# A change to a kernel

A Trainium2 kernel in raw Bass. Each change is traced through the code before it is run; then its result is given, and at the end why.

## The inputs

From the reference program:

~~~python
D_MODEL = 1024
BATCH = 1
SEQ = 256
DEPTH = 1
GROUP_HEADS = 4
HEAD_DIM = 64
GROUP_WIDTH = GROUP_HEADS * HEAD_DIM
N_GROUPS = 4
D_MIX = N_GROUPS * GROUP_WIDTH
IN_SIZES = (GROUP_WIDTH, GROUP_WIDTH, GROUP_WIDTH, GROUP_WIDTH, GROUP_HEADS, GROUP_HEADS, GROUP_WIDTH, GROUP_WIDTH, GROUP_WIDTH, GROUP_WIDTH, GROUP_WIDTH, GROUP_WIDTH, GROUP_WIDTH, GROUP_WIDTH, GROUP_WIDTH, GROUP_WIDTH)
N_IN = sum(IN_SIZES)
MLSTM_F_OFFSET = 4 * GROUP_WIDTH + GROUP_HEADS
MLSTM_CHUNK = 64
HGRN_CHUNK = 64
SCONV_WIDTH = 3
MOBA_BLOCK = 256
MOBA_TOPK = 3
MOBA_QCHUNK = 32
REL_BUCKETS = 32
REL_MAX_DIST = 128
N_MEM = 256
CROSS_HEADS = 4
CROSS_HEAD_DIM = 128
CROSS_WIDTH = CROSS_HEADS * CROSS_HEAD_DIM
D_FF = 2816
FFN_CONV_WIDTH = 3
RMS_EPS = 1e-6
NEG_BIG = -1e30
FOX_HEADS = 8
NSA_HEADS = 8
NSA_GROUPS = 2
NSA_HPG = NSA_HEADS // NSA_GROUPS
BRANCH_WIDTH = 512
N_BRANCH = 2
N_NSA_BRANCH = 3
ROPE_DIM = HEAD_DIM // 4
ROPE_THETA = 500000.0
Q_BLOCK = 128
CMP_LEN = 32
def setup_inputs(seed=0):
    out = dict(first_inputs(seed))
    for name, value in second_inputs(seed + 1).items():
        if name != "x":
            out[name + "_2"] = value
    return out
def setup_inputs(seed=0):
    import zlib
    import numpy as np
    out = dict(_drawn_inputs(seed))
    spreads = {}
    factors = {'mlstm_norm': 3.443,
     'hgrn_norm': 3.324,
     'ffn_conv_b': 8.0,
     'norm_mix_2': 8.0,
     'fox_f_bias_2': 64.0,
     'nsa_cmp_pos_2': 8.0,
     'norm_ffn_2': 8.0,
     'peer_u_2': 2.932,
     'norm_final_2': 8.122}
    for name, (base, spread) in spreads.items():
        noise = np.random.default_rng([zlib.crc32(name.encode()), seed]).standard_normal(out[name].shape)
        drawn = base * np.exp(spread * noise) if base else spread * noise
        out[name] = jnp.asarray(drawn.astype(out[name].dtype))
    for name, factor in factors.items():
        out[name] = (out[name] * factor).astype(out[name].dtype)
    return out
~~~

## The kernel

This version passes the check below. Parts that the changes do not touch are left out, as marked.

~~~python
from contextlib import ExitStack
import numpy as np
import concourse.bass as bass
from concourse import mybir
P = 128
T = 256
NT = T // P
DM = 1024
KC = DM // P
PC = 1024
NR = 4
NB = 4
HD = 64
# ... lines 14 to 17 left out
NCMP = 15
NKEY = 128
PH = 8
TOPK = 16
# ... lines 22 to 35 left out
R1 = [("mv", O_MV), ("hi", O_HI), ("av", O_AV), ("mo", O_MO), ("hg", O_HG)]
# ... lines 37 to 44 left out
for _name, _w in [("ident", 128), ("iota", 128), ("maskR", 2 * 256), ("maskT", 256), ("oh", 512), ("lvl", 8 * 128),
                  ("reset", 512), ("cosq", 256), ("sinq", 256), ("rot", 128), ("cosc", 30), ("sinc", 30),
                  ("iota16", 16), ("maskC", 2 * NCMP), ("valid", 2)]:
# ... lines 48 to 52 left out
for _name, _w in [("b1", 18), ("bi", 1), ("bf", 1), ("g_mix", 8), ("g_mem", 8), ("g_cross", 8), ("g_ffn", 8),
                  ("g_mix2", 8), ("g_ffn2", 8), ("sconv", 6), ("lb", 2), ("fconv", 66), ("fb", 22), ("foxb", 1), ("rel", 4), ("w2k", 128), ("w2v", 64), ("wg1", 64), ("wg2", 256), ("pos", 64)]:
# ... lines 55 to 57 left out
def slots():
# ... lines 59 to 65 left out
    s += [("cw1", j) for j in range(2)]
    s += [("merge", i) for i in range(8)]
# ... lines 68 to 85 left out
def att_units(kind):
# ... lines 87 to 90 left out
    if kind == "cmp":
        return [(kind, t, list(range(4 * g, 4 * g + 4)), NCMP) for t in range(2) for g in range(2)]
# ... lines 93 to 96 left out
ATT3 = att_units("fox") + att_units("cmp") + att_units("slc") + att_units("win")
UNITS = ATT1 + ATT2 + ATT3
# ... lines 99 to 108 left out
def jobs():
    out = []
    n = {}
    def job(name, sem):
        n[sem] = n.get(sem, 0) + 1
        out.append((name, sem, n[sem]))
    def attention(units, u0):
# ... lines 116 to 121 stand in the diff
                job(("turn", u0 + i - 1), "att_turned")
            if i >= 2:
                job(("pv", u0 + i - 2), "att_out")
    def norm(k):
        for c in range(4):
# ... lines 127 to 176 left out
            job(("ngT",), "ng_ready")
    job(("kc",), "t2_copied")
    job(("vc",), "t2_copied")
    for i in range(2):
        job(("fv", i), "r2_copied")
# ... lines 182 to 192 stand in the diff
    for i in range(4):
        job(("mT", i), "mT_ready")
    norm(5)
    for i in range(8):
        job(("pq", i), "pq_copied")
# ... lines 198 to 207 left out
def build(nc, a):
    with ExitStack() as ctx:
        sems = {}
        def S(name):
            if name not in sems:
                sems[name] = ctx.enter_context(nc.semaphore(name))
            return sems[name]
        BASE = -(-nc.sbuf_base // 32) * 32
        def sb(name, at, n, dt=F32):
            return nc.alloc_sbuf_tensor_at("sb_" + name, [P, n], dt, offset=BASE + 4 * at)[:]
        small = sb("small", 0, 160)
        wide = max(-(-NCOLS // 8) * 8, 3 * T)
        columns = sb("cols", 160, wide)
        cols = columns[:, 0:NCOLS]
        at = 160 + wide
        fixc = sb("fixc", at, 256)
        at += 256
# ... lines 225 to 230 stand in the diff
        at += 2 * KC * T
        gwh, gwl = sb("gwh", at, 320, F32R), sb("gwl", at + 320, 320, F32R)
        at += 640
        early = sb("early", at - 640, 2 * T).rearrange("p (b t) -> p b t", b=2)
        AREA_AT = at
        AREA = (nc.sbuf_usable_end - BASE) // 32 * 8 - AREA_AT
        area = sb("area", AREA_AT, AREA)
# ... lines 238 to 247 left out
        def K(name, lo=0, n=None):
            at, w = CONST[name]
            if at < 256:
                return fixc[:, at + lo:at + (w if n is None else lo + n)]
            at -= 256
            return const[:, at + lo:at + (w if n is None else lo + n)]
        def C(name, lo=0, n=1):
            at, _ = COLS[name]
            return cols[:, at + lo:at + lo + n]
        ident = K("ident")
# ... lines 258 to 267 left out
        def split(name, pl, n):
            at = AREA_AT + pl.at
            pl.take(2 * n)
            return sb(name + "h", at, n, F32R), sb(name + "l", at + n, n, F32R)
# ... lines 272 to 276 left out
        RR = {"hi": r1[:, 0], "av": r1[:, 1], "mo": r1[:, 2], "hg": r1[:, 3]}
# ... lines 278 to 308 left out
        kw = pl.take(2 * 16 * 2 * NCMP).rearrange("p (j l n g) -> p j l n g", j=2, l=16, n=NCMP)
        kwh, kwl = (z.rearrange("p (j l n) -> p j l n", j=2, l=16) for z in split("kw", pl, 2 * 16 * 2 * NCMP))
# ... lines 311 to 315 left out
        cb = pl.take(6 * T).rearrange("p (k t) -> p k t", k=6)
        sel8 = pl.take(8 * T).rearrange("p (h t) -> p h t", h=8)
        chid = pl.take(64).rearrange("p (j n) -> p j n", j=2)
        ckc = pl.take(96).rearrange("p (k n) -> p k n", k=3)
        cvr = pl.take(128).rearrange("p (g d) -> p g d", g=2)
# ... lines 321 to 326 stand in the diff
        keys = pl.take(16 * NKEY).rearrange("p (k n) -> p k n", k=16)
        ps = pl.take(NT * 16 * NKEY).rearrange("p (t k n) -> p t k n", t=NT, k=16)
        top = pl.take(16 * TOPK).rearrange("p (k n) -> p k n", k=16)
        topi = pl.take(16 * TOPK).rearrange("p (k n) -> p k n", k=16)
        best = pl.take(PH * TOPK).rearrange("p (h n) -> p h n", h=PH)
        besti = pl.take(PH * TOPK).rearrange("p (h n) -> p h n", h=PH)
        part = pl.take(2 * PH * TOPK).rearrange("p (k h n) -> p k h n", k=2, h=PH)
# ... lines 334 to 359 left out
        bank_ready = [S(f"bank{b}_ready") for b in range(NB)]
        def got(eng, name):
            n = JOB[name]
            eng.wait_ge(bank_ready[n % NB], n // NB + 1)
            return ring[:, n % NB, :]
        def stepper(eng, chain):
            counts = {}
            def link(ins, name=chain):
                counts[name] = counts.get(name, 0) + 1
                ins.then_inc(S(name), 1)
                eng.wait_ge(S(name), counts[name])
# ... lines 371 to 399 left out
        def _(pe):
            mm = nc.tensor.matmul
            def bank(name):
                n = JOB[name]
                if n >= NB:
                    _, sem, value = JOBS[n - NB]
                    pe.wait_ge(S(sem), value)
                return ring[:, n % NB, :]
            def done(ins, name):
                ins.then_inc(bank_ready[JOB[name] % NB], 1)
# ... lines 410 to 414 left out
            def piece(key, k):
                q = 2 * SLOT_AT[key] + k
                pe.wait_ge(S("lo_ready"), q + 1)
                return q, q % NR
            def mm3(out, w, x, first, last, q=0):
                ins = mm(out, w[0], x[0], start=first, stop=False)
                if q > 0:
                    ins.then_inc(S("piece_free"), 1)
                mm(out, w[0], x[1], start=False, stop=False)
                return mm(out, w[1], x[0], start=False, stop=last)
            def part(b, f):
                return f(hi[:, b, :]), f(lo[:, b, :])
# ... lines 427 to 436 left out
            def proj_fresh(name, key, k):
                b = bank(name).rearrange("p (k t) -> p k t", k=2)
                q, r = piece(key, 0)
                for c in range(KC):
# ... lines 441 to 444 left out
                    if c == 0 and q > 0:
                        ins.then_inc(S("piece_free"), 1)
# ... lines 447 to 465 left out
            def proj_R(name, key):
                b = bank(name).rearrange("p (t n) -> p t n", t=2)
                (q0, r0), (q1, r1_) = piece(key, 0), piece(key, 1)
                for t in range(NT):
                    tok = slice(t * P, (t + 1) * P)
                    for c in range(KC):
                        k = c % 4
                        q = q0 if (t, c) == (0, 0) else q1 if (t, c) == (1, 4) else 0
                        ins = mm3(b[:, t, :], (XH[:, c, tok], XL[:, c, tok]),
                                  part(r0 if c < 4 else r1_, lambda z: z[:, k * 256:(k + 1) * 256]),
                                  c == 0, c == KC - 1, q)
                done(ins, name)
            def proj_acc(use, keys, src):
                last = 2 * len(keys) - 1
                def products(c, q, r, t, free):
                    for n in range(2):
                        tok = slice(t * P, (t + 1) * P)
                        ins = mm3(acc[:, t, n, :], (src[0][:, c, tok], src[1][:, c, tok]),
                                  part(r, lambda z: z[:, n * 512:(n + 1) * 512]), c == 0, c == last,
                                  q if free and n == 0 else 0)
                    return ins
                for i, key in enumerate(keys[:-1]):
                    if use == 3:
                        pe.wait_ge(S("ffn_hidden"), 2 * i + 2)
                    for k in range(2):
                        q, r = piece(key, k)
# ... lines 492 to 497 left out
                held = [piece(keys[-1], k) for k in range(2)]
# ... lines 499 to 502 left out
            def merge_half(j, t):
                if t == 0 and j >= 4:
                    pe.wait_ge(S("merge_gated"), j - 3)
                b = acc[:, j % 4 // 2, j % 2, t * 256:(t + 1) * 256]
                tok = slice(t * P, (t + 1) * P)
                (q0, r0), (q1, r1_) = piece(("merge", j), 0), piece(("merge", j), 1)
                for c in range(KC):
                    k = c % 4
                    q = q0 if (t, c) == (0, 0) else q1 if (t, c) == (1, 4) else 0
                    ins = mm3(b, (XH[:, c, tok], XL[:, c, tok]),
                              part(r0 if c < 4 else r1_, lambda z: z[:, k * 256:(k + 1) * 256]),
                              c == 0, c == KC - 1, q)
                if t:
                    ins.then_inc(S("merge_done"), 1)
            def gate_T(out, w, lo, n):
                for c in range(KC):
                    ins = mm3(out, (w[0][:, c, lo:lo + n], w[1][:, c, lo:lo + n]), (XH[:, c, :], XL[:, c, :]),
                              c == 0, c == KC - 1)
                return ins
            def rows_to_T(name, src, c0, n=2):
                b = bank(name).rearrange("p (c t) -> p c t", c=2)
                for ci in range(n):
                    for t in range(NT):
                        ins = nc.tensor.transpose(b[:, ci, t * P:(t + 1) * P],
                                                  src[:, t, (c0 + ci) * P:(c0 + ci + 1) * P], ident)
                done(ins, name)
            def score(u):
                kind, t, heads, n = UNITS[u]
                if kind == "cmp":
                    pe.wait_ge(S("roped_all"), 1)
                    pe.wait_ge(S("cmpk_ready"), 1)
                b = bank(("score", u))
                tok = slice(t * P, (t + 1) * P)
                for i in EVEN_ODD[len(heads)]:
# ... lines 537 to 540 left out
                    r = slice((h % 2) * HD, (h % 2) * HD + HD)
                    if kind == "moba":
                        ins = mm(o, TT["aq"][r, h // 2, tok], TT["ak"][r, h // 2, 0:n], start=True, stop=True)
                    elif kind == "cross":
                        ins = mm(o, cqT[:, h, tok], ckT[:, h, :], start=True, stop=True)
                    elif kind == "fox":
                        mm(o, fqT[r, h // 2, tok], fkT[r, h // 2, 0:n], start=True, stop=False)
                        e = slice((h % 2) * HD, (h % 2) * HD + 8)
                        mm(o, cb[e, 4, tok], sel8[e, h, 0:n], start=False, stop=False)
                        ins = mm(o, sel8[e, h, 0:P], cb[e, 5, 0:n], start=False, stop=True)
                    else:
                        g, hp = h // 4, h % 4
                        r = slice(g * HD, g * HD + HD)
                        if kind == "cmp":
                            k = ckc[r, 2, g * NCMP:(g + 1) * NCMP]
                        else:
                            k = kkT[r, 0 if kind == "slc" else 1, 0:n]
                        ins = mm(o, nqT[r, hp, tok], k, start=True, stop=True)
                done(ins, ("score", u))
            def turn(u):
                kind, t, heads, n = UNITS[u]
                b = bank(("turn", u))
                pe.wait_ge(S("att_exp"), u + 1)
                k = min(n, P)
                for i in range(len(heads) * n // k):
                    ins = nc.tensor.transpose(b[0:k, i * P:(i + 1) * P], attP[:, u % 2, i * k:(i + 1) * k], ident)
                done(ins, ("turn", u))
# ... lines 568 to 573 stand in the diff
                d = P if kind == "cross" else HD
                for i, h in enumerate(heads):
                    for j in range(nk):
                        if kind == "moba":
                            v = RR["av"][:, j, h * HD:(h + 1) * HD]
                        elif kind == "cross":
                            v = cv[:, j, h * P:(h + 1) * P]
                        elif kind == "fox":
                            v = fv[:, j, h * HD:(h + 1) * HD]
                        elif kind == "cmp":
                            v = cvr[0:NCMP, h // 4, :]
                        else:
                            at = (0 if kind == "slc" else P) + (h // 4) * HD
                            v = vv[:, j, at:at + HD]
                        ins = mm(b[:, i * d:(i + 1) * d], attT[0:k, u % 2, (i * nk + j) * P:(i * nk + j + 1) * P], v,
                                 start=j == 0, stop=j == nk - 1)
                done(ins, ("pv", u))
            def attention(units, u0):
                for i in range(len(units) + 2):
                    if i < len(units):
                        score(u0 + i)
                    if units is ATT1 and i < len(MEM):
                        if i == 0:
                            proj_fresh(MEM[i], MEM[i], 1)
# ... lines 598 to 603 stand in the diff
                        turn(u0 + i - 1)
                    if i >= 2:
                        pv(u0 + i - 2)
            pe.wait_ge(S("ld_const"), 16)
            norm_T(0)
# ... lines 609 to 613 left out
            def level(lv):
                pe.wait_ge(S("hg_x"), lv + 1)
                for t in range(NT):
                    b = bank(("hG", lv, t))
                    for h in EVEN_ODD[4]:
                        if h == 1:
                            fence(ins)
                        r = slice((h % 2) * HD, (h % 2) * HD + HD)
# ... lines 622 to 626 left out
                        ins = mm(b[:, h * P:(h + 1) * P], ks, qs, start=True, stop=True)
                    done(ins, ("hG", lv, t))
            ML = [(0, [0, 1], slice(0, T)), (0, [2, 3], slice(0, T)), (1, [0, 1, 2, 3], slice(P, T))]
            def mlstm_unit(u):
                s, heads, tok = ML[u]
                n = tok.stop - tok.start
                b = bank(("mD", u))
                for i, h in enumerate(heads):
                    ins = mm(b[:, i * n:(i + 1) * n], sel4[0:4, h, :], gi[0:4, 6, tok], start=True, stop=True)
                done(ins, ("mD", u))
                b = bank(("mQK", u))
                for i in EVEN_ODD[len(heads)]:
# ... lines 639 to 641 left out
                    r = slice((h % 2) * HD, (h % 2) * HD + HD)
                    ins = mm(b[:, i * n:(i + 1) * n], TT["mk"][r, h // 2, s * P:(s + 1) * P], TT["mq"][r, h // 2, tok],
                             start=True, stop=True)
                done(ins, ("mQK", u))
# ... lines 646 to 648 left out
            b = bank(("gate",)).rearrange("p (k t) -> p k t", k=2)
            for k in range(2):
                ins = gate_T(b[0:4, k, :], gw1, 4 * k, 4)
            done(ins, ("gate",))
            input_slot(1)
            pe.wait_ge(S("rel_ready"), 1)
            done(mm(bank(("bias",))[0:4, :], C("rel", 0, 4)[0:33], K("oh")[0:33], start=True, stop=True), ("bias",))
# ... lines 656 to 663 left out
            b = bank(("hOff",))
            for h in EVEN_ODD[4]:
                if h == 1:
                    fence(ins)
                r = slice((h % 2) * HD, (h % 2) * HD + HD)
                at = (h // 2) * T
                ins = mm(b[:, h * P:(h + 1) * P], hgX[r, LV % 2, at:at + P], hgX[r, LV % 2, at + P:at + T],
                         start=True, stop=True)
            done(ins, ("hOff",))
            pe.wait_ge(S("ml_rows"), 1)
            pe.wait_ge(S("ml_em"), 1)
            b = bank(("mgT",))
            for q in range(2):
                for t in range(NT):
                    i = 2 * q + t
                    ins = nc.tensor.transpose(b[:, 4 * i:4 * i + 4], gi[0:4, 2 + q, t * P:(t + 1) * P], ident[0:4, 0:4])
            done(ins, ("mgT",))
# ... lines 681 to 690 left out
            for t in range(NT):
                b = bank(("mO", t))
                for h in range(4):
                    o = b[:, h * 65:(h + 1) * 65]
                    w0 = WT[:, h // 2, (h % 2) * T + t * P:(h % 2) * T + (t + 1) * P]
                    ins = mm(o, w0, v1[:, 0, h, :], start=True, stop=t == 0)
                    if t:
                        ins = mm(o, WT[:, 2, h * P:(h + 1) * P], v1[:, 1, h, :], start=False, stop=True)
                done(ins, ("mO", t))
            pe.wait_ge(S("hg_off"), 1)
            for t in range(NT):
                b = bank(("hO", t))
                for h in range(4):
                    o = b[:, h * HD:(h + 1) * HD]
                    ins = mm(o, hgA[:, t, h, :], RR["hi"][:, t, h * HD:(h + 1) * HD], start=True, stop=t == 0)
                    if t:
                        ins = mm(o, hgA[:, 2, h, :], RR["hi"][:, 0, h * HD:(h + 1) * HD], start=False, stop=True)
                done(ins, ("hO", t))
# ... lines 709 to 733 left out
            for i, key in enumerate(T2):
# ... lines 735 to 738 left out
                if i == 0:
                    gw2 = tuple(z[:, 64:320].rearrange("p (c n) -> p c n", c=KC) for z in (gwh, gwl))
                    done(gate_T(bank(("gate2",))[0:32, 0:T], gw2, 0, 32), ("gate2",))
                if i == 1:
                    pe.wait_ge(S("gate2_copied"), 1)
                    b = bank(("ngT",))
                    for t in range(NT):
                        ins = nc.tensor.transpose(b[:, 32 * t:32 * t + 32], gates2[0:32, t * P:(t + 1) * P], ident[0:32, 0:32])
                    done(ins, ("ngT",))
# ... lines 748 to 751 left out
            proj_R(("vv",), ("vv",))
            pe.wait_ge(S("t2_copied"), 9)
            for i in range(3):
                b = bank(("rope", i)).rearrange("p (k t) -> p k t", k=2)
                for k in range(2):
# ... lines 757 to 786 stand in the diff
                rows_to_T(("ysT", i), ofox if i < 2 else onsa, 2 * (i % 2))
            pe.wait_ge(S("ysT_ready"), 4)
            pe.wait_ge(S("merge_gated"), 8)
            proj_acc(4, [("branch", i) for i in range(2)], X2)
            proj_acc(5, [("branch", i) for i in range(2, 4)], (XH[:, 4:8], XL[:, 4:8]))
            for t in range(NT):
                pe.wait_ge(S("merged"), t + 1)
                for h in range(2):
                    b = bank(("mT", 2 * t + h))
                    for i in range(4):
                        c = 4 * h + i
                        ins = nc.tensor.transpose(b[:, i * P:(i + 1) * P], mg[:, t, 0, c * P:(c + 1) * P], ident)
                    done(ins, ("mT", 2 * t + h))
# ... lines 800 to 807 left out
            for t in range(NT):
                for q in range(4):
                    b = bank(("ps", t, q))
                    for k in range(4):
                        ins = mm(b[:, k * P:(k + 1) * P], pqT[:, 4 * q + k, t * P:(t + 1) * P], keys[:, 4 * q + k, :],
                                 start=True, stop=True)
                    done(ins, ("ps", t, q))
            pe.wait_ge(S("acc_free"), NT * 6)
            def hidden_ahead(n, k, chunks=range(KC)):
# ... lines 817 to 821 left out
                for c in chunks:
                    w = part(r, lambda z: z[:, c * P:(c + 1) * P])
                    ins = mm(o, w[0], XH[:, c, :], start=c == 0, stop=False)
                    if c == 0:
                        ins.then_inc(S("piece_free"), 1)
                    mm(o, w[0], XL[:, c, :], start=False, stop=False)
                    ins = mm(o, w[1], XH[:, c, :], start=False, stop=c == KC - 1)
# ... lines 829 to 831 left out
            for t in range(NT):
# ... lines 833 to 835 left out
                b = bank(("rT", t))
                pe.wait_ge(S("routes"), t + 1)
                for k in range(3):
                    ins = nc.tensor.transpose(b[:, k * P:(k + 1) * P], rout[:, k, :], ident)
                done(ins, ("rT", t))
# ... lines 841 to 847 left out
            with pe.Fori(0, AHEAD_TABLE // 4) as i:
                for j in range(8):
# ... lines 850 to 852 left out
                    for k in range(4):
                        ins = mm(ring[:, j % NB, k * NKEY:(k + 1) * NKEY], hot[:, j % 2, 0, k, :],
# ... lines 855 to 860 left out
            def hidden(q, r, b):
                pe.wait_ge(S("lo_ready"), q + 1)
                for c in range(KC):
                    w = part(r, lambda z: z[:, c * P:(c + 1) * P])
                    ins = mm(ring[:, b, 0:T], w[0], XH[:, c, :], start=c == 0, stop=False)
                    if c == 0:
                        ins.then_inc(S("piece_free"), 1)
                    mm(ring[:, b, 0:T], w[0], XL[:, c, :], start=False, stop=False)
                    ins = mm(ring[:, b, 0:T], w[1], XH[:, c, :], start=False, stop=c == KC - 1)
                ins.then_inc(S("ex_hidden"), 1)
            def spread(n, b, q, r, start=False, stop=False):
                pe.wait_ge(S("lo_ready"), q + 1)
                pe.wait_ge(S("ex_coef"), n + 3)
                for t in range(NT):
                    tok = slice(t * P, (t + 1) * P)
                    for n_ in range(2):
                        v = part(r, lambda z: z[:, n_ * 512:(n_ + 1) * 512])
                        o = acc[:, t, n_, :]
                        ins = mm(o, ch[:, b % 2, tok], v[0], start=start, stop=False, skip_group_check=not start)
                        if (t, n_) == (0, 0):
                            ins.then_inc(S("piece_free"), 1)
                        mm(o, ch[:, b % 2, tok], v[1], start=False, stop=False, skip_group_check=True)
                        ins = mm(o, cl[:, b % 2, tok], v[0], start=False, stop=stop)
# ... lines 884 to 903 left out
        def _(act):
# ... lines 905 to 908 left out
            def root_of(src, t, out):
                at = ss[:, t:t + 1] if out is rms else ss[:, NT + t:NT + t + 1]
# ... lines 911 to 921 left out
            def round_piece(q, r):
                act.wait_ge(S(f"raw{r}"), 16 * (q // NR + 1) if isinstance(q, int) else q[1])
                if not isinstance(q, int) or q >= NR:
                    act.wait_ge(S("piece_free"), (q if isinstance(q, int) else q[0]) - NR + 1)
                A(hi[:, r, :], raw[:, r, :], ACT.Copy).then_inc(S("hi_ready"), 1)
            def feed(key):
                q = 2 * SLOT_AT[key] + 2
                for q in (q, q + 1):
                    if q < npiece:
                        round_piece(q, q % NR)
            def norm_T(k, g):
                for j in range(4):
                    t, h = j // 2, j % 2
                    b = got(act, ("xn", k, j))
                    for i in range(4):
                        c = 4 * h + i
                        ins = A(XH[:, c, t * P:(t + 1) * P], b[:, i * P:(i + 1) * P], ACT.Copy, scale=C(g, c))
                    link(ins, "xnh_ready")
            def turned(name, c):
                b = got(act, name).rearrange("p (c t) -> p c t", c=2)
                link(A(XH[:, c:c + 2, :], b, ACT.Copy), "xh_ready")
            def copy_job(name, dst, sem, func=ACT.Copy):
                b = got(act, name)
                link(A(dst, b[:, 0:dst.free_size()] if dst.ndim == 2 else
                       b.rearrange("p (k t) -> p k t", k=2)[:, :, 0:dst.shape[2]], func), sem)
            def merge_copy(j):
                act.wait_ge(S("merge_done"), j + 1)
                link(A(mg[:, :, j // 4, (j % 4) * 256:(j % 4) * 256 + 256],
                       acc[:, j % 4 // 2, j % 2, :].rearrange("p (t n) -> p t n", t=2), ACT.Copy), "merge_gated")
            def attention(units, u0):
                for i in range(len(units) + 1):
                    if i < len(units):
                        u = u0 + i
                        kind, t, heads, n = UNITS[u]
                        act.wait_ge(S("att_max"), u + 1)
                        for k in range(len(heads)):
# ... lines 958 to 963 stand in the diff
                        copy_job(name, ckT[:, 2 * k:2 * k + 2, :] if kind == "ck" else cv[:, :, 256 * k:256 * k + 256],
                                 "ckv_copied")
                    halves = merge_halves(i) if units is ATT3 else []
                    for j, t in halves:
                        if t == 0:
                            feed(("merge", j))
                    if i >= 1:
                        u = u0 + i - 1
                        kind, t, heads, n = UNITS[u]
                        b = got(act, ("turn", u))
                        k = min(n, P)
                        m = len(heads) * n // k * P
                        if u >= 2:
                            got(act, ("pv", u - 2))
                        link(A(attT[0:k, u % 2, 0:m], b[0:k, 0:m], ACT.Copy), "att_turned")
                    for j, t in halves:
                        if t:
                            merge_copy(j)
# ... lines 982 to 993 left out
            link(A(gwh, cols[:, COLS["wg1"][0]:COLS["wg1"][0] + 320], ACT.Copy), "gwh_ready")
# ... lines 995 to 1000 left out
            def input_copy(i):
                name = T1[i][0]
                b = got(act, ("T1", i)).rearrange("p (k t) -> p k t", k=2)
                func = {"hf": ACT.Sigmoid, "hq": ACT.Silu}.get(name, ACT.Identity)
                A(TT[name][:, 0, :], b[:, 0, :], func, bias=C("b1", 2 * i))
                link(A(TT[name][:, 1, :], b[:, 1, :], func, bias=C("b1", 2 * i + 1)), "t1_copied")
# ... lines 1007 to 1015 left out
            b = got(act, ("gate",)).rearrange("p (k t) -> p k t", k=2)
            link(A(gi[0:4, 0, :], b[0:4, 0, :], ACT.Identity, bias=C("bi")[0:4]))
            link(A(gi[0:4, 1, :], b[0:4, 1, :], ACT.Identity, bias=C("bf")[0:4]), "gates_copied")
# ... lines 1019 to 1024 left out
            link(A(relv[0:4, :], got(act, ("bias",))[0:4, :], ACT.Copy), "relvec_copied")
# ... lines 1026 to 1081 left out
            for f in range(FC + 1):
                if f < FC:
                    feed(("up", f))
                    b = got(act, ("up", f))
                    link(A(gpad[:, f % 2, 2:258], b[:, 0:T], ACT.Copy), "ff_gate")
# ... lines 1087 to 1096 left out
            for i in range(7):
                feed(T2[i])
                if i == 1:
                    b = got(act, ("gate2",))
                    link(A(cb[0:8, 0, :], b[0:8, 0:T], ACT.Identity, bias=C("foxb")[0:8]), "flog_copied")
# ... lines 1102 to 1106 left out
                if i == 1:
                    link(A(ng, got(act, ("ngT",))[:, 0:64].rearrange("p (t n) -> p t n", t=NT)[:, :, 8:32], ACT.Copy), "ng_ready")
            for j, name in enumerate((("kc",), ("vc",))):
                feed(name)
                b = got(act, name).rearrange("p (k t) -> p k t", k=2)
                A(kc2[0:HD, j, :, :], b[0:HD], ACT.Copy)
                A(kc2[HD:P, j, :, T - 1:T], b[HD:P, :, T - 1:T], ACT.Copy)
                link(A(kc2[HD:P, j, :, 0:T - 1], b[HD:P, :, 1:T], ACT.Copy), "t2_copied")
            for i in range(2):
                feed(("fv", i))
# ... lines 1117 to 1130 stand in the diff
            feed(("branch", 0))
            link(A(mg, mg, ACT.Sigmoid), "merge_sigmoid")
            for i in range(1, 4):
                feed(("branch", i))
            for i in range(4):
                link(A(XH[:, 4 * (i % 2):4 * (i % 2) + 4, i // 2 * P:(i // 2 + 1) * P],
                       got(act, ("mT", i)).rearrange("p (c t) -> p c t", c=4), ACT.Copy), "mTh_ready")
# ... lines 1138 to 1147 left out
            for t in range(NT):
                for q in range(4):
                    b = got(act, ("ps", t, q))
                    link(A(ps[:, t, 4 * q:4 * q + 4, :].rearrange("p k n -> p (k n)"), b, ACT.Copy), "ps_copied")
# ... lines 1152 to 1154 left out
            def activate_ahead(m, k, i):
# ... lines 1156 to 1158 left out
                A(early[:, k % 2, :], acc[:, k % 2, 0, 0:T], ACT.Gelu).then_inc(S("early_gelu"), 1)
# ... lines 1160 to 1177 left out
            with act.Fori(0, AHEAD_TABLE // 4) as i:
                for j in range(4):
                    round_ahead(ROUTES_AT[1] + j, i)
                    for q in (2 * j, 2 * j + 1):
                        g = 8 * i + q
                        act.wait_ge(S("hot_used"), g + 3)
                        A(table[:, bass.ds(4 * g, 4), :], ring[:, q % NB, :].rearrange("p (t n) -> p t n", t=4),
                          ACT.Copy).then_inc(S("tabled"), 1)
                    activate_ahead(ROUTES_AT[1] + j, j, i)
            def activate(n, b):
                act.wait_ge(S("ex_hidden"), n - (AHEAD - 1))
                act.wait_ge(S("ex_coef"), n - 1)
                A(gel[:, b, :], ring[:, b, 0:T], ACT.Gelu).then_inc(S("ex_gelu"), 1)
# ... lines 1191 to 1228 left out
        def _(dve):
# ... lines 1230 to 1241 left out
            def rest_norm(k, g):
                for j in range(4):
                    t, h = j // 2, j % 2
                    b = got(dve, ("xn", k, j))
                    dve.wait_ge(S("xnh_ready"), 4 * k + j + 1)
                    for i in range(4):
                        c = 4 * h + i
                        at = slice(t * P, (t + 1) * P)
                        ins = stt(out=XL[:, c, at], in0=b[:, i * P:(i + 1) * P], scalar=C(g, c),
                                  in1=XH[:, c, at].bitcast(F32), op0=ALU.mult, op1=ALU.subtract)
                    link(ins, "xT_ready")
            def rest_turned(name, c, sem):
                b = got(dve, name).rearrange("p (c t) -> p c t", c=2)
# ... lines 1255 to 1258 left out
            def remainder(q, r):
                dve.wait_ge(S("hi_ready"), q + 1)
                tt(lo[:, r, :], raw[:, r, :], hi[:, r, :].bitcast(F32), ALU.subtract).then_inc(S("lo_ready"), 1)
            def feed(key):
                q = 2 * SLOT_AT[key] + 2
                remainder(q, q % NR)
                remainder(q + 1, (q + 1) % NR)
            def post_norm(use):
                dve.wait_ge(S("ld_gain"), 16 * use)
                for t in range(NT):
# ... lines 1269 to 1271 left out
                    link(tt(x[:, t, :], x[:, t, :], tmp, ALU.add), "resid" if t else "resid_first")
            def attention(units, u0):
                for i in range(len(units) + 2):
                    if i < len(units):
# ... lines 1276 to 1278 left out
                        b = got(dve, ("score", u))[:, 0:m * n].rearrange("p (h s) -> p h s", h=m)
# ... lines 1280 to 1282 left out
                        scale = P ** -0.5 if kind == "cross" else HD ** -0.5
                        if kind == "moba":
                            bias = (rel0 if t == 0 else rel1)[:, heads[0]:heads[0] + m, :]
                        elif kind == "cmp":
                            bias = K("maskC", t * NCMP, NCMP).unsqueeze(1).to_broadcast([P, m, n])
                        else:
                            bias = K("maskR", t * 256, n).unsqueeze(1).to_broadcast([P, m, n])
                        if kind == "cross":
                            link(ts(o, b, scale, None, ALU.mult), "att_scaled")
# ... lines 1292 to 1297 stand in the diff
                        if i == 0:
                            head_norm(0, hm, rows1[:, 5 * GW:6 * GW], RR["mo"])
                        if i == 1:
                            head_norm(1, ho, rows1[:, 6 * GW:7 * GW], RR["hg"])
                    if units is ATT3:
                        for j in merge_feeds(i):
                            feed(("merge", j))
                    if i >= 2:
# ... lines 1306 to 1308 left out
                        d = P if kind == "cross" else HD
                        dve.wait_ge(S("att_exp"), u + 1)
                        link(V.reciprocal(ars[:, 0:m], asum[:, u % 4, 0:m]))
                        if kind in ("cmp", "slc", "win"):
                            g = ng[:, t, :].rearrange("p (h k) -> p h k", k=3)[:, heads[0]:heads[0] + m,
                                                                              ("cmp", "slc", "win").index(kind)]
                            link(tt(ars[:, 0:m], ars[:, 0:m], g, ALU.mult))
                            if kind == "cmp":
                                link(ts(ars[:, 0:m], ars[:, 0:m], K("valid", t, 1), None, ALU.mult))
                        b = got(dve, ("pv", u))[:, 0:m * d].rearrange("p (h d) -> p h d", h=m)
# ... lines 1319 to 1322 left out
                        if kind in ("slc", "win"):
                            o = ott[:, 0:m * d]
                            link(tt(o.rearrange("p (h d) -> p h d", h=m), b, r, ALU.mult))
                            link(tt(dst, dst, o, ALU.add), "att_out")
                        else:
                            link(tt(dst3, b, r, ALU.mult), "att_out")
            def head_sums(k, src):
# ... lines 1330 to 1332 left out
                link(V.tensor_reduce(hnm[k], sq, AX.X, ALU.add))
                link(ts(hnm[k], hnm[k], 1.0 / HD, EPS, ALU.mult, ALU.add), "hn_ms")
            def head_norm(k, src, g, gates):
# ... lines 1336 to 1338 left out
                link(tt(s8, s8, hnm[k].unsqueeze(2).to_broadcast([P, 8, HD]), ALU.mult))
# ... lines 1340 to 1354 left out
            link(V.memset(C("rel", 0, 4)[32:33], NEG), "rel_ready")
            link(V.tensor_copy(sel4[0:4], ident[0:4, 0:4].unsqueeze(2).to_broadcast([4, 4, P])), "sel_ready")
            link(tt(lbw[:, 0:2], C("lb", 0, 2), C("lb", 0, 2), ALU.subtract), "lb_shift")
# ... lines 1358 to 1364 left out
            link(V.tensor_tensor_scan(row[4], row[7], row[3], 0.0, ALU.mult, ALU.add))
# ... lines 1366 to 1370 left out
            link(tt(row[7], row[4], row[5], ALU.add), "ml_rows")
# ... lines 1372 to 1375 left out
            link(ts(lbw[:, 0:2], lbw[:, 6:8], -1.0, 1.0, ALU.mult, ALU.add))
# ... lines 1377 to 1379 left out
            for c in range(2):
                link(ts(TT["hf"][:, c, :], TT["hf"][:, c, :], lbw[:, c:c + 1], lbw[:, 6 + c:7 + c], ALU.mult, ALU.add))
            link(ts(hgX[:, 0, :], g, 1e-18, None, ALU.max), "hg_f")
            link(ts(hk, g, -1.0, 1.0, ALU.mult, ALU.add), "hg_x")
# ... lines 1384 to 1463 left out
            for c in range(2):
# ... lines 1465 to 1467 left out
                link(stt(out=o, in0=pad[:, c, 2:258], scalar=C("sconv", 4 + c), in1=o, op0=ALU.mult, op1=ALU.add))
# ... lines 1469 to 1477 left out
            for t in range(NT):
                b = got(dve, ("mO", t))[:, 0:260].rearrange("p (h d) -> p h d", h=4)
# ... lines 1480 to 1482 left out
                link(tt(hm3[:, t], b[:, :, 0:HD], den[:, 4:8].unsqueeze(2).to_broadcast([P, 4, HD]), ALU.mult), "ml_h")
            head_sums(0, hm)
            for t in range(NT):
                link(V.tensor_copy(ho[:, t, :], got(dve, ("hO", t))[:, 0:GW]), "hg_out")
# ... lines 1487 to 1489 left out
            got(dve, MEM[-1])
# ... lines 1491 to 1510 left out
            for f in range(FC + 1):
                if f < FC:
# ... lines 1513 to 1515 left out
                    link(ts(o, p[:, 0:256], C("fconv", f), C("fb", f), ALU.mult, ALU.add))
                    link(stt(out=o, in0=p[:, 1:257], scalar=C("fconv", 22 + f), in1=o, op0=ALU.mult, op1=ALU.add))
                    link(stt(out=o, in0=p[:, 2:258], scalar=C("fconv", 44 + f), in1=o, op0=ALU.mult, op1=ALU.add),
                         "ff_conv")
                if f:
                    dve.wait_ge(S("ff_silu"), f)
                    b = got(dve, ("up", f - 1))
# ... lines 1523 to 1530 left out
            link(V.tensor_copy(sel8[0:8], ident[0:8, 0:8].unsqueeze(2).to_broadcast([8, 8, T])))
# ... lines 1532 to 1539 left out
            link(V.tensor_tensor_scan(r8[3], r8[4], r8[2], 0.0, ALU.mult, ALU.add))
            link(ts(r8[4], r8[3], HD ** 0.5, None, ALU.mult))
            link(ts(r8[5], r8[3], -HD ** 0.5, None, ALU.mult))
            feed(T2[2])
            for k in (4, 5):
                link(V.tensor_copy(cb[HD:HD + 8, k, :], r8[k]))
            feed(T2[3])
            link(V.tensor_copy(sel8[HD:HD + 8], sel8[0:8]), "fox_rows")
# ... lines 1548 to 1553 left out
            for j in range(2):
                for half in range(2):
                    v = kc2[:, j].rearrange("p g (a l e) -> p e l a g", l=8, e=2)[:, 0, :, half:half + NCMP, :]
                    at = slice(8 * half, 8 * half + 8)
                    pos = C("pos", 0, 64).rearrange("p (j l g) -> p j l g", j=2, l=16)[:, j, at, :]
                    link(tt(kw[:, j, at], v, pos.unsqueeze(2).to_broadcast([P, 8, NCMP, 2]), ALU.add))
            w = kw.rearrange("p j l n g -> p j l (n g)")
            link(V.tensor_copy(kwh, w))
            link(tt(kwl, w, kwh.bitcast(F32), ALU.subtract), "kw_split")
# ... lines 1563 to 1569 stand in the diff
                link(tt(r, b, K("sinq").unsqueeze(1).to_broadcast([P, 2, T]), ALU.mult), "roped")
# ... lines 1571 to 1580 stand in the diff
                rest_turned(("ysT", i), 2 * i, "ysT_ready")
            dve.wait_ge(S("merge_sigmoid"), 1)
            for br in range(2):
                feed(("branch", 2 * br))
                feed(("branch", 2 * br + 1))
                for t in range(NT):
# ... lines 1587 to 1589 left out
                    if br:
                        link(tt(mg[:, t, 0, :], mg[:, t, 0, :], mg[:, t, 1, :], ALU.add), "merged")
            for i in range(4):
                b = got(dve, ("mT", i)).rearrange("p (c t) -> p c t", c=4)
# ... lines 1594 to 1598 left out
            for t in range(NT):
                dve.wait_ge(S("acc_ready"), NT * 5 + t + 1)
                link(tt(x[:, t, :], x[:, t, :], accf[:, t, :], ALU.add), "resid" if t else "resid_first")
# ... lines 1602 to 1607 left out
            partu = part.bitcast(U32)
# ... lines 1609 to 1611 left out
            def routes_T(t):
                b = got(dve, ("rT", t))[:, 0:3 * P].rearrange("p (k t) -> p k t", k=3)
                link(V.tensor_copy(rT[:, :, t * P:(t + 1) * P], b), "rT_copied")
            for t in range(NT):
# ... lines 1616 to 1643 left out
                for h in range(PH):
                    ins = tt(cand[:, h, :].rearrange("p (a b) -> p a b", a=TOPK),
                             top[:, 2 * h, :].unsqueeze(2).to_broadcast([P, TOPK, TOPK]),
                             top[:, 2 * h + 1, :].unsqueeze(1).to_broadcast([P, TOPK, TOPK]), ALU.add)
# ... lines 1648 to 1667 left out
                link(tt(best, best, wneg.unsqueeze(2).to_broadcast([P, PH, TOPK]), ALU.add), "best_ready")
                link(ts(partu[:, 0], bestu, 4, None, ALU.logical_shift_right))
                link(ts(partu[:, 1], bestu, 15, None, ALU.bitwise_and))
                link(V.tensor_copy(part, partu))
                for side in range(2):
                    link(tt(pick.rearrange("p h k j -> p (h k) j"),
                            part[:, side].rearrange("p h k -> p (h k)").unsqueeze(2).to_broadcast([P, P, TOPK]),
# ... lines 1675 to 1746 left out
def constants():
    c = np.zeros((P, NCONST), np.float32)
    def put(name, v):
        at, w = CONST[name]
# ... lines 1751 to 1789 left out
    rot = np.zeros((P, P), np.float32)
# ... lines 1791 to 1824 left out
        kind, i = key[0], (key[1] if len(key) > 1 else 0)
        s = span(256 * i)
        if kind in ("T1", "R1"):
            return chunked(w1, span((T1 if kind == "T1" else R1)[i][1]))
        if kind in ("ck", "cv", "cq"):
# ... lines 1830 to 1838 left out
        if kind in ("fq", "fk", "fv"):
# ... lines 1840 to 1844 left out
        if kind in ("kc", "vc"):
# ... lines 1846 to 1867 left out
        at, w = COLS[name]
# ... lines 1869 to 1902 left out
~~~

## The check

Each version is built for the chip and then run in the instruction-level simulator with its race detector on. The run must end, and the outputs must be finite and agree with the reference within bounds. A version can fail by a data race, a semaphore race, a deadlock, NaN or inf, wrong values, a read of memory that it has not written, or a refusal by the build. The simulator fills memory that was never written with NaN and refuses most reads of bytes that still belong to an earlier tile.

## Change 1, to the kernel above

~~~diff
--- before.py
+++ after.py
@@ -116,6 +116,9 @@
         for i in range(len(units) + 2):
             if i < len(units):
                 job(("score", u0 + i), "att_scaled")
+            if units is ATT3 and i == 0:
+                job(("crot",), "crot_done")
+                job(("cv2",), "cv2_done")
             if u0 == 0 and i < len(MEM):
                 job(MEM[i], "ckv_copied")
             if 1 <= i <= len(units):
@@ -182,11 +185,9 @@
     job(("vv",), "r2_copied")
     for i in range(3):
         job(("rope", i), "roped")
-    for j in range(2):
-        job(("chid", j), "chid_done")
+    job(("crow",), "crow_copied")
+    job(("chid",), "chid_done")
     job(("ck2",), "ck2_done")
-    job(("crot",), "crot_done")
-    job(("cv2",), "cv2_done")
     attention(ATT3, len(ATT1) + len(ATT2))
     for i in range(4):
         job(("ysT", i), "ysT_ready")
@@ -225,6 +226,7 @@
         raw = sb("raw", at, NR * PC).rearrange("p (r n) -> p r n", r=NR)
         hi = sb("hi", at + NR * PC, NR * PC, F32R).rearrange("p (r n) -> p r n", r=NR)
         lo = sb("lo", at + 2 * NR * PC, NR * PC, F32R).rearrange("p (r n) -> p r n", r=NR)
+        halves = sb("halves", at + NR * PC, 2 * NR * PC, F32R).rearrange("p (s r n) -> p s r n", s=2, r=NR)
         at += 3 * NR * PC
         XH = sb("XH", at, KC * T, F32R).rearrange("p (c t) -> p c t", c=KC)
         XL = sb("XL", at + KC * T, KC * T, F32R).rearrange("p (c t) -> p c t", c=KC)
@@ -321,6 +323,7 @@
         ofox = pl.take(NT * 512).rearrange("p (t n) -> p t n", t=NT)
         onsa = pl.take(NT * 512).rearrange("p (t n) -> p t n", t=NT)
         ott = pl.take(512)
+        crow = ott[0:2 * NCMP].rearrange("p (j s n) -> p j s n", j=2, s=2)
         mg = pl.take(NT * 2 * DM).rearrange("p (t b n) -> p t b n", t=NT, b=2)
         pl = Place(stage)
         pqT = pl.take(16 * T).rearrange("p (k t) -> p k t", k=16)
@@ -568,6 +571,8 @@
             def pv(u):
                 kind, t, heads, n = UNITS[u]
                 b = bank(("pv", u))
+                if kind == "cmp":
+                    pe.wait_ge(S("cv2_done"), 1)
                 pe.wait_ge(S("att_turned"), u + 1)
                 k = min(n, P)
                 nk = n // k
@@ -598,6 +603,8 @@
                         else:
                             (proj_T if MEM[i][0] == "ck" else proj_R)(MEM[i], MEM[i])
                     if units is ATT3:
+                        if i == 0:
+                            compressed_keys()
                         for j, t in merge_halves(i):
                             merge_half(j, t)
                     if 1 <= i <= len(units):
@@ -757,30 +764,39 @@
                     ins = mm(b[:, k, :], K("rot"), t2[:, 8 + 2 * i + k, :], start=True, stop=True)
                 done(ins, ("rope", i))
             pe.wait_ge(S("kw_split"), 1)
+            b = bank(("crow",))[0:2 * NCMP].rearrange("p (j s n) -> p j s n", j=2, s=2)
             for j in range(2):
-                b = bank(("chid", j))
-                (q0, r0), (q1, r1_) = piece(("cw1", j), 0), piece(("cw1", j), 1)
-                for lp in range(16):
-                    k = lp % 8
-                    ins = mm3(b[:, 0:2 * NCMP], part(r0 if lp < 8 else r1_, lambda z: z[:, k * P:(k + 1) * P]),
-                              (kwh[:, j, lp, :], kwl[:, j, lp, :]), lp == 0, lp == 15,
-                              q0 if lp == 0 else q1 if lp == 8 else 0)
-                done(ins, ("chid", j))
+                for k in range(2):
+                    q, r = piece(("cw1", j), k)
+                    for i in range(8):
+                        lp = 8 * k + i
+                        rows = halves[:, :, r, i * P:(i + 1) * P]
+                        ins = mm(b[:, j], kwh[:, j, lp, :], rows, start=lp == 0, stop=False)
+                        if i == 0:
+                            ins.then_inc(S("piece_free"), 1)
+                        ins = mm(b[:, j], kwl[:, j, lp, :], rows, start=False, stop=lp == 15)
+            done(ins, ("crow",))
             pe.wait_ge(S("acc_free"), NT * 3)
             merge_half(0, 0)
-            pe.wait_ge(S("chid_done"), 2)
+            pe.wait_ge(S("crow_copied"), 1)
+            b = bank(("chid",))
+            for j in range(2):
+                for s in range(2):
+                    ins = mm(b[:, 32 * j:32 * j + 30], crow[:, j, s], ident[0:30, 0:30], start=s == 0, stop=s == 1)
+            done(ins, ("chid",))
+            merge_half(0, 1)
+            pe.wait_ge(S("chid_done"), 1)
             done(mm(bank(("ck2",))[:, 0:30], C("w2k", 0, 128), chid[:, 0, 0:30], start=True, stop=True), ("ck2",))
-            merge_half(0, 1)
-            pe.wait_ge(S("ck2_done"), 1)
-            done(mm(bank(("crot",))[:, 0:30], K("rot"), ckc[:, 0, 0:30], start=True, stop=True), ("crot",))
-            b = bank(("cv2",))
-            for g in range(2):
-                ins = mm(b[0:NCMP, g * HD:(g + 1) * HD], chid[:, 1, g * NCMP:(g + 1) * NCMP], C("w2v", 0, 64),
-                         start=True, stop=True)
-            done(ins, ("cv2",))
+            def compressed_keys():
+                pe.wait_ge(S("ck2_done"), 1)
+                done(mm(bank(("crot",))[:, 0:30], K("rot"), ckc[:, 0, 0:30], start=True, stop=True), ("crot",))
+                b = bank(("cv2",))
+                for g in range(2):
+                    ins = mm(b[0:NCMP, g * HD:(g + 1) * HD], chid[:, 1, g * NCMP:(g + 1) * NCMP], C("w2v", 0, 64),
+                             start=True, stop=True)
+                done(ins, ("cv2",))
             pe.wait_ge(S("fox_rows"), 1)
             pe.wait_ge(S("r2_copied"), 3)
-            pe.wait_ge(S("cv2_done"), 1)
             attention(ATT3, len(ATT1) + len(ATT2))
             pe.wait_ge(S("att_out"), len(UNITS))
             for i in range(4):
@@ -958,6 +974,9 @@
                             ins = A(attP[:, u % 2, k * n:(k + 1) * n], attS[:, u % 2, k * n:(k + 1) * n], ACT.Exp,
                                     bias=amx[:, u % 4, k:k + 1], accum_out=asum[:, u % 4, k:k + 1])
                         link(ins, "att_exp")
+                    if units is ATT3 and i == 0:
+                        link(A(cvr[0:NCMP].rearrange("p g d -> p (g d)"), got(act, ("cv2",))[0:NCMP, 0:P], ACT.Copy),
+                             "cv2_done")
                     if units is ATT1:
                         kind, k = name = MEM[i]
                         feed(name)
@@ -1117,14 +1136,17 @@
                 copy_job(("fv", i), fv[:, :, 256 * i:256 * i + 256], "r2_copied")
             feed(("vv",))
             copy_job(("vv",), vv, "r2_copied")
+            feed(("cw1", 0))
+            feed(("cw1", 1))
+            link(A(crow.rearrange("p j s n -> p (j s n)"), got(act, ("crow",))[0:2 * NCMP], ACT.Copy), "crow_copied")
+            feed(("merge", 0))
+            b = got(act, ("chid",))
             for j in range(2):
-                feed(("cw1", j))
-                b = got(act, ("chid", j))
-                link(A(chid[:, j, 0:30].rearrange("p (g n) -> p n g", g=2), b[:, 0:30].rearrange("p (n g) -> p n g", g=2), ACT.Gelu), "chid_done")
-            feed(("merge", 0))
+                ins = A(chid[:, j, 0:30].rearrange("p (g n) -> p n g", g=2),
+                        b[:, 32 * j:32 * j + 30].rearrange("p (n g) -> p n g", g=2), ACT.Gelu)
+            link(ins, "chid_done")
+            merge_copy(0)
             link(A(ckc[:, 0, 0:30], got(act, ("ck2",))[:, 0:30], ACT.Copy), "ck2_done")
-            link(A(cvr[0:NCMP].rearrange("p g d -> p (g d)"), got(act, ("cv2",))[0:NCMP, 0:P], ACT.Copy), "cv2_done")
-            merge_copy(0)
             attention(ATT3, len(ATT1) + len(ATT2))
             for i in range(4):
                 turned(("ysT", i), 2 * i)
@@ -1292,6 +1314,10 @@
                         else:
                             link(stt(out=o, in0=b, scalar=scale, in1=bias, op0=ALU.mult, op1=ALU.add), "att_scaled")
                         link(V.tensor_reduce(amx[:, u % 4, 0:m], o, AX.X, ALU.max, negate=True), "att_max")
+                    if units is ATT3 and i == 0:
+                        link(tt(ckc[:, 1, 0:30], got(dve, ("crot",))[:, 0:30], K("sinc"), ALU.mult), "crot_done")
+                        link(tt(ckc[:, 2, 0:30], ckc[:, 0, 0:30], K("cosc"), ALU.mult))
+                        link(tt(ckc[:, 2, 0:30], ckc[:, 2, 0:30], ckc[:, 1, 0:30], ALU.add), "cmpk_ready")
                     if units is ATT1:
                         if i < len(MEM):
                             feed(MEM[i])
@@ -1563,7 +1589,7 @@
             feed(("fv", 1))
             feed(("vv",))
             dve.wait_ge(S("ng_ready"), 1)
-            for i in range(3):
+            def roped(i):
                 b = got(dve, ("rope", i)).rearrange("p (k t) -> p k t", k=2)
                 o = t2[:, 8 + 2 * i:10 + 2 * i, :]
                 r = rt[:, i % 2, :].rearrange("p (k t) -> p k t", k=2)
@@ -1571,10 +1597,10 @@
                 link(tt(o, o, K("cosq").unsqueeze(1).to_broadcast([P, 2, T]), ALU.mult))
                 link(tt(o, o, r, ALU.add), "roped_all" if i == 2 else "dve_step")
             feed(("cw1", 0))
+            roped(0)
             feed(("cw1", 1))
-            link(tt(ckc[:, 1, 0:30], got(dve, ("crot",))[:, 0:30], K("sinc"), ALU.mult), "crot_done")
-            link(tt(ckc[:, 2, 0:30], ckc[:, 0, 0:30], K("cosc"), ALU.mult))
-            link(tt(ckc[:, 2, 0:30], ckc[:, 2, 0:30], ckc[:, 1, 0:30], ALU.add), "cmpk_ready")
+            roped(1)
+            roped(2)
             feed(("merge", 0))
             attention(ATT3, len(ATT1) + len(ATT2))
             for i in range(4):
~~~

### Trace

1. The hunks in order.
- jobs(): `crot` and `cv2` move behind the first ATT3 score. The two `chid` jobs become `crow` then one `chid`.
- build: `halves`, an F32R view [P,2,4,1024] at `at + NR * PC`, and `crow`, a view on `ott`.
- PE pv: a `cv2_done` wait for cmp. PE attention: `compressed_keys()` at i == 0.
- PE cw1 block: operands swapped, 256 moving columns, one bank `crow`. Then `chid` as identity products, and `merge_half(0, 1)` moves before `ck2`.
- PE: the pre-attention `cv2_done` wait is removed.
- ACT: the cvr copy moves into attention. The crow copy is new, chid becomes one link, and merge_copy(0) moves before ck2.
- DVE: the crot arithmetic moves into attention, and the ropes are split around the feeds.

2. Does `halves` name the right bytes? `hi` starts at at+4096 words and `lo` at at+8192. In "(s r n)" with r=4 and n=1024, s steps 4096, so s=0 is hi and s=1 is lo. `halves[:, :, r, i*P:(i+1)*P]` is [128,2,128] with element steps 4096 and 1. Partitions come from dim 0 only, and 4096 fits the 16-bit step. The bytes are written through `hi` by ACT and `lo` by DVE, both F32R. `piece` waits `lo_ready` q+1, and `remainder` waits `hi_ready` q+1 first, so both halves exist before the read. Whether a builder check looks up the writer by tensor name is not printed and the Trainium skill does not say; no printed line makes it a refusal.

3. Shapes of the cw1 products. `kwh[:, j, lp, :]` is [128,30] stationary and rows has 256 moving columns. The output is `b[:, j]` = [30,2,128] of a [30,2,2,128] bank: 512 fp32, 2048 bytes, exactly one bank. Passing `gate_T` already uses a narrow F32R stationary operand (4 columns). Each product computes kw.T @ w for w=hi and w=lo, with kwh and kwl both added. The sum over s is the full product, including the small lo*lo term.

4. Accumulation bits. For j=0, lp=0 opens with start and 32 matmuls accumulate. Then j=1, lp=0 starts in the same bank and quadrant. The Trainium skill's PSUM page says this clears bits across the bank but not data. Group j=0 had ended, so its values stay. The last matmul is kwl at lp=15, and `done(ins)` sits on it; matmuls complete in program order.

5. Are piece counts kept? Let the cw1,0 pieces be Q and Q+1, cw1,1 Q+2 and Q+3, merge 0 Q+4 and Q+5. The new loop increments `piece_free` at i==0 of each piece: Q, Q+1, Q+2, Q+3, as before. ACT rounding Q+4 waits Q+1, meaning the first product of Q+1 has completed and Q is finished. Slot (Q+4)%4 is Q's slot. That guards both halves, because the single matmul reads both.

6. Does the lookahead deadlock? ACT feed(cw1,0) rounds Q+2 (needs free Q-1) and Q+3 (free Q, met by crow's first matmul). DVE feed(cw1,0) makes their remainders before roped(0). PE can then reach Q+2 and increment Q+2. ACT feed(cw1,1) rounds Q+4 and Q+5, needing Q+1 and Q+2. DVE feed(cw1,1) follows roped(0), whose rope banks PE filled before crow. No cycle appears.

7. ACT then copies crow and runs feed(merge,0): Q+6 needs Q+3, Q+7 needs Q+4. Q+4's increment is in `merge_half(0, 0)`, which PE issues before waiting on `crow_copied`. Had it come after chid this could still have run, since ACT copies crow first; either order is free of a cycle.

8. Bank ring. Number rope0 R. rope1 is R+1, rope2 R+2, crow R+3, chid R+4, ck2 R+5, score0 R+6, crot R+7, cv2 R+8, score1 R+9, turn0 R+10, score2 R+11, turn1 R+12, pv0 R+13. PE issues exactly this order, with `compressed_keys()` between score0 and score1.
- crow waits vv's r2_copied 3.
- chid waits roped 1, ck2 roped 2, score0 roped 3.
- crot waits crow_copied 1, cv2 waits chid_done 1, score1 ck2_done 1.
- score2 waits crot_done 1 and turn1 cv2_done 1.
Each semaphore rises by one per job: chid links once, on the second ACT instruction.

9. Could PE wait for a roped that DVE holds back? roped 1 precedes feed(cw1,1), which needs only Q+2 from crow. roped 2 and 3 precede DVE feed(merge,0). Nothing in roped depends on chid or ck2. It closes.

10. chid products. `crow[:, j, s]` is [30,128] stationary and `ident[0:30, 0:30]` moving, both fp32 from partition 0. The output [128,30] lands at 0..29 or 32..61. s=0 starts, s=1 adds; j=1's start clears bits of a finished group. ACT reads those columns only, in the same "(n g)" order as kw, and the Gelu comes after the sum. The first Gelu has no increment of its own; the ACT queue is strict FIFO and the linked second one stands behind it, the pattern of the `kc` copies.

11. Is the crow copy legal and initialised? `ott[0:2 * NCMP]` cuts partitions, giving [30,512]. All 512 columns of partitions 0..29 are written by step 3. PE waits `crow_copied` before reading. Later DVE writes `ott` only in slc/win, after bank increments behind the chid products on PE. Does anything older own those bytes? `mg` follows `ott` in the same placement and was already written about here. The earlier stage layouts are left out.

12. merge_copy(0). PE runs chid, merge_half(0,1), waits chid_done, then ck2. ACT runs chid, merge_copy(0) waiting merge_done 1, then ck2. Both are in matching order. The acc bank is read only after t=1's last product, as before.

13. Moved small operations. crot waits `ck2_done` 1, so ckc[:,0] is ready; DVE reads it after crot's bank increment, which PE made after that wait. ACT's cv2 copy comes after unit 0's exps, and those need only att_max, which DVE posts before it waits for crot. PE reaches cv2 without either. The merge feeds inside attention stand behind these, while PE needs the pieces they make only after cv2.

14. Removed wait: `cv2_done` before ATT3. fox reads `fv`, not `cvr`. cmp pv now waits `cv2_done` before reading cvr, and cmp score keeps `cmpk_ready` and `roped_all`. ckc[:,2] and cvr have no other printed reader on PE.

15. Python scope. `compressed_keys` is defined before the ATT3 call, and earlier calls do not reach its name. ACT's `halves` is local to its attention, while PE uses the outer view. Whether unprinted PE lines rebind that name cannot be told.

16. Weighing. No printed line yields a race, cycle or wrong value. The riskiest new access is the two-half moving read through `halves`; `pe.wait_ge(S("lo_ready"), q + 1)` closes its readiness and the i==0 `piece_free` increment its reuse. What remains is a builder objection to the aliased F32R name, or an unseen tenant of `ott`. The forecast is that it passes.

Verdict before the run: it passes the check (chance of passing: 84 in 100).

### Result

The version read memory that it had not written, or went out of bounds.

~~~text
RuntimeError: Attempt to read data for sbuf tensor sb_halves_55 (id: 12) accessed memory that's potentially conflicting with
  - sb_hi_53 (line 218, 
~~~

## Trying a fix

The message refuses a read through `sb_halves_55` because its bytes potentially conflict with `sb_hi_53`; line 218 belongs to `sb_hi_53` and, by count, is the allocation inside `sb`. The rest is cut, so any further owner is unseen. `hi` covers words `at+4096` to `at+8191`, `lo` the next 4096, and the added `halves` allocation covers both. ACT fills the first through `hi` and DVE the second through `lo`; the crow products then read them as `rows` from a third tensor that nobody writes. The waits order events but do not make that tensor the owner. A repair must give writers and readers one allocation. Deriving `hi` and `lo` from `halves` does this at every use and keeps the two-half product. The new `crow` already is a view of `ott`.

~~~diff
--- before.py
+++ after.py
@@ -225,7 +225,6 @@
         at += 256
         raw = sb("raw", at, NR * PC).rearrange("p (r n) -> p r n", r=NR)
-        hi = sb("hi", at + NR * PC, NR * PC, F32R).rearrange("p (r n) -> p r n", r=NR)
-        lo = sb("lo", at + 2 * NR * PC, NR * PC, F32R).rearrange("p (r n) -> p r n", r=NR)
         halves = sb("halves", at + NR * PC, 2 * NR * PC, F32R).rearrange("p (s r n) -> p s r n", s=2, r=NR)
+        hi, lo = halves[:, 0], halves[:, 1]
         at += 3 * NR * PC
         XH = sb("XH", at, KC * T, F32R).rearrange("p (c t) -> p c t", c=KC)
~~~

Writes through `hi` and `lo` now belong to `halves`, so the crow products read the tensor that was written. Both views keep shape [P, 4, 1024], their addresses and F32R, and no space or semaphore count changes. The remaining risk is a fault that the refusal hid: the earlier owner of the bytes under `crow`, the moved jobs, or a left-out line that relies on `hi` and `lo` being separate tensors. The traced counts close, so passing is likely. Chance of passing: 84 in 100.

The patched version passed the check.

The run confirms that the refusal came from the separate allocations and that no fault of the moved jobs or of `crow` stood behind it in this check; the patched version was not run on a chip. Addresses, instructions and waits are as before, so the patch only quiets the check. It gives up nothing of the change. Separate products on `hi` and `lo` would also avoid the read, but would lose the joined 256-column product.

## Why change 1 failed

The deciding rule is in the statement of the check: the simulator refuses most reads of bytes that still belong to an earlier tile. The message, which names `sb_halves_55` against `sb_hi_53`, shows that it goes by the tensor, not by the address alone. The passing kernel read these bytes through `hi` and `lo`, the tensors they were written through.

On a chip (not run) the operand is a start address with steps, as the Trainium skill's SBUF page describes it, and `lo_ready` orders the read. Only the checker objects.

The trace in hindsight. Step 2 went wrong. It saw that the bytes are "written through `hi` by ACT and `lo` by DVE" and closed with "no printed line makes it a refusal". It looked for a builder check only and took equal addresses and a met `lo_ready` as enough, although the statement of the check gives the simulator's refusal. A search for a write through `halves` finds none, which settles the read before the run. Step 16 kept the alias only as a possible "builder objection", the wrong stage, and forecast a pass.

Step 11 applied a test of ownership to `crow`, a slice of `ott` that is written under that tensor before it is read. The ring order, piece counts and bank size in steps 3 to 9 hold, and the patched version passed with those lines unchanged.

To carry over. When a change adds a second `alloc_sbuf_tensor_at` name over live bytes, check that the bytes are written through that same tensor before each read. Equal addresses and correct semaphores do not meet this simulator's test of ownership, while views sliced from one allocation share one owner.
